# A change to a kernel

A Trainium2 kernel in raw Bass. Each change is traced through the code before it is run; then its result is given, and at the end why.

## The inputs

From the reference program:

~~~python
D_MODEL = 1024
BATCH = 1
SEQ = 512
DEPTH = 1
CHUNK = 64
MIX_WIDTH = D_MODEL
LRU_WIDTH = MIX_WIDTH // 2
ATT_WIDTH = MIX_WIDTH - LRU_WIDTH
LRU_BLOCKS = 8
LRU_BLOCK_W = LRU_WIDTH // LRU_BLOCKS
CONV_W = 4
LRU_C = 8.0
ATT_HEADS = 8
ATT_HEAD_DIM = ATT_WIDTH // ATT_HEADS
Q_BLOCK = 128
D_FF = -(-8 * D_MODEL // (3 * 256)) * 256
IN_COLS = 2 * LRU_WIDTH + 3 * ATT_WIDTH
EPS = 1e-6
CONV_WIDTH = D_MODEL // 2
CONV_GROUPS = 8
CONV_K = 3
ATTN_HEADS = 8
HEAD_DIM = 64
ATTN_WIDTH = ATTN_HEADS * HEAD_DIM
N_BRANCH = 2
FFN_HIDDEN = 2816
FFN_CONV_K = 3
IN_SPLITS = (CONV_WIDTH, CONV_WIDTH, CONV_WIDTH, ATTN_WIDTH, ATTN_WIDTH, ATTN_WIDTH, ATTN_HEADS, N_BRANCH * D_MODEL)
IN_WIDTH = sum(IN_SPLITS)
_drawn_inputs = setup_inputs
def setup_inputs(seed=0):
    out = dict(first_inputs(seed))
    for name, value in second_inputs(seed + 1).items():
        if name != "x":
            out[name + "_2"] = value
    return out
def setup_inputs(seed=0):
    import zlib
    import numpy as np
    out = dict(_drawn_inputs(seed))
    spreads = {}
    factors = {'b_rg': 8.0,
     'b_ig': 8.0,
     'norm_mix_g_2': 2.859,
     'b_gate_2': 8.0,
     'norm_ffn_g_2': 12.461,
     'norm_f_g_2': 7.704}
    for name, (base, spread) in spreads.items():
        noise = np.random.default_rng([zlib.crc32(name.encode()), seed]).standard_normal(out[name].shape)
        drawn = base * np.exp(spread * noise) if base else spread * noise
        out[name] = __import__('jax').numpy.asarray(drawn.astype(out[name].dtype))
    for name, factor in factors.items():
        out[name] = (out[name] * factor).astype(out[name].dtype)
    return out
~~~

## The kernel

This version passes the check below. Parts that the changes do not touch are left out, as marked.

~~~python
from contextlib import ExitStack
import concourse.bass as bass
from concourse import mybir
F32 = mybir.dt.float32
F32R = mybir.dt.float32r
BF16 = mybir.dt.bfloat16
ALU = mybir.AluOpType
ACT = mybir.ActivationFunctionType
P = 128
TOKENS = 512
D = 1024
DC = D // P
TB = TOKENS // P
WIDTH = 512
WC = WIDTH // P
HEADS = 8
HD = WIDTH // HEADS
FF = 2816
FC = FF // P
EPS = 1e-6
SCALE = HD ** -0.5
MASKED = -1e30
SLAB = 2048
COLS_A = SLAB // DC
ROWS_B = SLAB // WIDTH
FFN_STEPS = FF // COLS_A
CAUSAL = sum(TOKENS - P * b for b in range(TB))
KEY_AT = [0, 512, 1024, 896]
QUERY_AT = [896, 1024, 512, 0]
QUERY_ORDER = [3, 2, 0, 1]
ROWS = [("norm_mix", 8), ("norm_ffn", 8), ("norm_final", 8), ("conv_w", 16), ("conv_b", 4), ("b_rg", 4),
        ("b_ig", 4), ("lru_lambda", 4), ("norm_lru_out", 4), ("norm_att_out", 4), ("norm_mix_g_2", 8),
        ("b_gate_2", 16), ("conv_mix_w_2", 12), ("norm_ffn_g_2", 8)]
AT = {}
_n = 0
FIRST_ROWS = ROWS[0][1]
for _name, _rows in ROWS:
    AT[_name] = _n
    _n += _rows
NROWS = _n
TAP_ROWS = 3 * 2 * FC // 2
SLABS = []
def _add(w, kind, k0, nk, c0, nc_):
    SLABS.append((w, kind, k0, nk, c0, nc_))
    return len(SLABS) - 1
def _cols_a(w, c0, n):
    first = len(SLABS)
    for j in range(n // COLS_A):
        _add(w, "A", 0, DC, c0 + j * COLS_A, COLS_A)
    return first
def _down(w):
    first = len(SLABS)
    for half in range(2):
        for k0 in range(0, FC, ROWS_B):
            _add(w, "B", k0, min(ROWS_B, FC - k0), half * WIDTH, WIDTH)
    return first
S_LX = _cols_a("w_in", 0, WIDTH)
S_LG = _cols_a("w_in", WIDTH, WIDTH)
S_Q = _cols_a("w_in", 2 * WIDTH, WIDTH)
S_K = _cols_a("w_in", 3 * WIDTH, WIDTH)
S_V = _add("w_in", "B", 0, ROWS_B, 4 * WIDTH, WIDTH)
_add("w_in", "B", ROWS_B, ROWS_B, 4 * WIDTH, WIDTH)
S_OUT_LRU = _add("w_out", "B", 0, WC, 0, WIDTH)
_add("w_out", "B", 0, WC, WIDTH, WIDTH)
S_OUT_ATT = _add("w_out", "B", WC, WC, 0, WIDTH)
_add("w_out", "B", WC, WC, WIDTH, WIDTH)
S_FFN = len(SLABS)
# ... lines 68 to 70 left out
S_DOWN = _down("w_ffn_out")
F_AT = 6 * WIDTH
# ... lines 73 to 77 left out
S_CC = _cols_a("w_in_2", WIDTH, WIDTH)
S_CIN = _cols_a("w_in_2", 2 * WIDTH, WIDTH)
S_CB = _cols_a("w_in_2", 0, WIDTH)
S_GC = _cols_a("w_in_2", F_AT + HEADS, D)
S_OC2 = _add("w_out_conv_2", "B", 0, WC, 0, WIDTH)
_add("w_out_conv_2", "B", 0, WC, WIDTH, WIDTH)
S_GA = _cols_a("w_in_2", F_AT + HEADS + D, D)
# ... lines 85 to 87 left out
S_UP = len(SLABS)
# ... lines 89 to 92 left out
N_SLABS = len(SLABS)
DOWN_SLABS = (N_SLABS - S_DOWN2) // 2
GROUP = []
# ... lines 96 to 101 left out
def src_count(q):
    return q + 1 - (WC if q >= C_M2 else 0)
def bank_of(g):
    return 4 * (g % 2)
def head_bank(h):
    return 5 - 3 * (h % 2)
def pair_bank(c):
    return c % 2
def _shares_count(g):
    s = GROUP.index(g)
    return s < S_LG or S_Q <= s < S_FFN or S_K2 <= s < S_GC or S_OC2 <= s < S_GA or S_OA2 <= s < S_O2
EVICTED_BEFORE = [sum(_shares_count(k) for k in range(g)) for g in range(GROUP[-1] + 1)]
def freed(g):
# ... lines 115 to 131 left out
    return "evicted", 1 + EVICTED_BEFORE[g]
C_MIX, C_LRU, C_ATT, C_FFN, C_MIX2, C_Z2, C_O2, C_M2, C_UP2 = 0, 8, 12, 16, 24, 32, 36, 40, 48
N_MIX, N_LRU, N_ATT, N_FFN, N_FINAL, N_MIX2, N_FFN2 = range(7)
SQ_FIRST = [0, 8, 12, 16, 24, 25, 40]
SQ_DONE = [8, 12, 16, 24, 39, 40, 48]
RSTD_AT = [0, 1, 2, 0, 1, 2, 0]
TURN = [0, 1, 2, 3, 5, 4, 6]
def two_blocks(nc, t, out):
    with ExitStack() as ctx:
        def sb(name, shape, dt=F32, where=None):
            return (where or ctx).enter_context(nc.sbuf_tensor(name, shape, dt))
        def sem(name):
            return ctx.enter_context(nc.semaphore(name))
        xT = sb("xT", [P, DC, TOKENS])
        raw = sb("raw", [P, 2, SLAB])
        w_hi = sb("w_hi", [P, 2, SLAB], F32R)
        w_lo = sb("w_lo", [P, 2, SLAB], F32R)
        tmp = sb("tmp", [P, 6, TOKENS])
        rstd = sb("rstd", [P, 3, TOKENS])
        acc = tmp[:, 2:4]
        sq = tmp[:, 4:6]
        par = sb("par", [P, NROWS + 2 * TAP_ROWS])
        ident = sb("ident", [P, P])
        ones = sb("ones", [P, P])
        neg_ones = sb("neg_ones", [P, P])
        neg_tri = sb("neg_tri", [P, P])
        ident_bf = sb("ident_bf", [P, P], BF16)
        mask_kq = sb("mask_kq", [P, P], BF16)
        mask_qk = sb("mask_qk", [P, P], BF16)
        small = sb("small", [P, 64])
        decay = sb("decay", [P, WC])
        f_bias = sb("f_bias", [HEADS, 1])
        eps = sb("eps", [P, 2])
        gain_both = sb("gain_both", [P, DC])
        act_scope = ExitStack()
        act_hi = sb("act_hi", [P, DC, TOKENS], F32R, act_scope)
        act_lo = sb("act_lo", [P, DC, TOKENS], F32R, act_scope)
        scope = ExitStack()
        hid_hi = sb("hid_hi", [P, FC, TOKENS], F32R, scope)
        hid_lo = sb("hid_lo", [P, FC, TOKENS], F32R, scope)
        scope.close()
        lx = sb("lx", [P, WC, TOKENS], F32, scope)
        lg = sb("lg", [P, WC, TOKENS], F32, scope)
        xc = sb("xc", [P, WC, TOKENS], F32, scope)
        inner = ExitStack()
        xin = sb("xin", [P, TB, D], F32, inner)
        first_rows = sb("first_rows", [FIRST_ROWS, P], F32, inner)
        rows = sb("rows", [NROWS - FIRST_ROWS, P], F32, inner)
        tap_rows = sb("tap_rows", [TAP_ROWS, 2, P], F32, inner)
        inner.close()
        qT = sb("qT", [P, WC, TOKENS], F32, scope)
        kT = sb("kT", [P, WC, TOKENS], F32, scope)
        v = sb("v", [P, TB, WIDTH], F32, scope)
        yatt = sb("yatt", [P, WC, TOKENS], F32, scope)
        gate_bd = sb("gate_bd", [P, 2, WC, P], F32, inner)
        gate_t = sb("gate_t", [P, 2, TOKENS], F32, inner)
        gate_i = sb("gate_i", [P, 2, TOKENS], F32, inner)
        root_t = sb("root_t", [P, 2, TOKENS], F32, inner)
        lru_rc = sb("lru_rc", [P, TOKENS], F32, inner)
        lru_a = sb("lru_a", [P, TOKENS], F32, inner)
        inner.close()
        stick = sb("stick", [P, 2, CAUSAL], F32, inner)
        soft = sb("soft", [P, 2, CAUSAL], F32, inner)
        att = sb("att", [P, 2, CAUSAL], F32, inner)
        inner.close()
        scope.close()
        m_hi = sb("m_hi", [P, DC, TOKENS], F32R, inner)
        inner.close()
        q2 = sb("q2", [P, WC, TOKENS], F32, scope)
        k2 = sb("k2", [P, WC, TOKENS], F32, scope)
        v2 = sb("v2", [P, TB, WIDTH], F32, scope)
        gc = sb("gc", [P, DC, TOKENS], F32, scope)
        fsum = sb("fsum", [HEADS, 2, TOKENS], F32, inner)
        inner.close()
        ga = sb("ga", [P, DC, TOKENS], F32, scope)
        m_lo = sb("m_lo", [P, DC, TOKENS], F32R, inner)
        inner.close()
        neg_f = sb("neg_f", [P, HEADS, TOKENS], F32, scope)
        conv_p = sb("conv_p", [P, WC, TOKENS], F32, inner)
        conv_u = sb("conv_u", [P, WC, TOKENS], F32, inner)
        inner.close()
        z_hi = sb("z_hi", [P, WC, TOKENS], F32R, inner)
        z_lo = sb("z_lo", [P, WC, TOKENS], F32R, inner)
        inner.close()
        probs = sb("probs", [P, 2, CAUSAL], F32, inner)
        probs_T = tmp[:, 0:5].rearrange("p a n -> p (a n)").rearrange("p (a n) -> p a n", a=2)
        inner.close()
        scope.close()
        act_scope.close()
        xnat = sb("xnat", [P, TB, D], F32, act_scope)
        gain_out = sb("gain_out", [P, D], F32, act_scope)
        junk = sb("junk", [P, WIDTH], F32, act_scope)
        act_scope.close()
        psum = ctx.enter_context(nc.psum_tensor("psum", [P, 8, TOKENS], F32))
        x_in = [sem(f"x_in{b}") for b in range(TB)]
        first_in, row_in = sem("first_in"), sem("row_in")
        bd_in, gain_in = sem("bd_in"), sem("gain_in")
        raw_in = [sem("raw_in0"), sem("raw_in1")]
        ident_zeroed, ident_set, const_set = sem("ident_zeroed"), sem("ident_set"), sem("const_set")
        bd_zeroed = sem("bd_zeroed")
        const_bf = sem("const_bf")
        row_read = sem("row_read")
        par_done, par_ready = sem("par_done"), sem("par_ready")
# ... lines 235 to 240 left out
        src_ready = sem("src_ready")
        act_hi_ready, act_lo_ready = sem("act_hi_ready"), sem("act_lo_ready")
        sq_ready, sq_summed = sem("sq_ready"), sem("sq_summed")
        ssq_done, root_done, rstd_ready = sem("ssq_done"), sem("root_done"), sem("rstd_ready")
        dve_step = sem("dve_step")
        act_step = sem("act_step")
        conv_done, gates_done, gate_read, tanh_done = sem("conv_done"), sem("gates_done"), sem("gate_read"), sem("tanh_done")
        root_t_done, gelu_done = sem("root_t_done"), sem("gelu_done")
        row_turned = sem("row_turned")
        lg_ready = sem("lg_ready")
        lru_scaled = sem("lru_scaled")
        z_done, z_abs, z_log, soft_ready = sem("z_done"), sem("z_abs"), sem("z_log"), sem("soft_ready")
        suffix_done, att_ready, pv_done = sem("suffix_done"), sem("att_ready"), sem("pv_done")
        ffn_gate, ffn_silu = sem("ffn_gate"), sem("ffn_silu")
        ffn_up, ffn_hidden = sem("ffn_up"), sem("ffn_hidden")
        hid_hi_ready, hid_lo_ready = sem("hid_hi_ready"), sem("hid_lo_ready")
        xn_sq, xn_mean = sem("xn_sq"), sem("xn_mean")
        f_abs = sem("f_abs")
        ms2_ready, f_pre, f_exp, f_ln, f_sum = sem("ms2_ready"), sem("f_pre"), sem("f_exp"), sem("f_ln"), sem("f_sum")
        negf_done, negf_ready = sem("negf_done"), sem("negf_ready")
        gate_pre, gate_ready = sem("gate_pre"), sem("gate_ready")
        s_done, s_max, p_exp, p_ready2, pt_done, pt_ready = sem("s_done"), sem("s_max"), sem("p_exp"), sem("p_ready2"), sem("pt_done"), sem("pt_ready")
        pv2_done = sem("pv2_done")
        up_scaled, up_tap, up_conv, up_silu = sem("up_scaled"), sem("up_tap"), sem("up_conv"), sem("up_silu")
        up_mid = sem("up_mid")
# ... lines 266 to 268 left out
        xn_turned, xn_ready, xn_sum, xn_root, xn_out, stored = sem("xn_turned"), sem("xn_ready"), sem("xn_sum"), sem("xn_root"), sem("xn_out"), sem("stored")
        def col(name, j, n=P):
            return par[0:n, AT[name] + j:AT[name] + j + 1]
        def tap_col(tap, chunk):
            return par[:, bass.ds(chunk + (NROWS + tap * 2 * FC), 1)]
        block = ctx.enter_context(nc.Block())
        @block.sync
        def _(sp):
            def load_slab(s, i=None):
                w, kind, k0, nk, c0, nc_ = SLABS[s]
                step = 0 if i is None else i
                if s >= 2 or i is not None:
                    sp.wait_ge(w_lo_ready, s - 1 + 2 * step)
                src = t[w][0].rearrange("(k p) n -> p k n", p=P)[:, k0:k0 + nk]
                src = src[:, :, c0:c0 + nc_] if i is None else src[:, :, bass.ds(i * COLS_A + c0, COLS_A)]
                dst = raw[:, s % 2, 0:nk * nc_].rearrange("p (k n) -> p k n", k=nk)
                sp.dma_start(dst, src).then_inc(raw_in[s % 2], 16)
# ... lines 286 to 326 left out
                sp.dma_start(out_rows[:, b, :], xnat[:, b, :]).then_inc(stored, 16)
            sp.wait_ge(stored, 16 * TB)
        @block.gpsimd
        def _(pool):
            g = nc.gpsimd
            g.memset(ident[:], 0.0).then_inc(ident_zeroed, 1)
            pool.wait_ge(ident_zeroed, 1)
            g.affine_select(out=ident[:], in_=ident[:], compare_op=ALU.not_equal, fill=1.0, base=0,
                            pattern=[[-1, P]], channel_multiplier=1).then_inc(ident_set, 1)
            g.memset(ones[:], 1.0).then_inc(const_set, 1)
            g.memset(eps[:, 0:1], EPS).then_inc(const_set, 1)
            g.memset(eps[:, 1:2], EPS * EPS).then_inc(const_set, 1)
            g.memset(neg_tri[:], -1.0).then_inc(const_set, 1)
            g.memset(tmp[:, 0, 0:2 * P], MASKED).then_inc(const_set, 1)
            g.memset(neg_ones[:], -1.0).then_inc(const_set, 1)
            pool.wait_ge(const_set, 6)
            g.affine_select(out=neg_tri[:], in_=neg_tri[:], compare_op=ALU.is_ge, fill=0.0, base=0,
                            pattern=[[-1, P]], channel_multiplier=1).then_inc(const_set, 1)
            g.affine_select(out=tmp[:, 0, 0:P], in_=tmp[:, 0, 0:P], compare_op=ALU.is_ge, fill=0.0, base=0,
                            pattern=[[-1, P]], channel_multiplier=1).then_inc(const_set, 1)
            g.affine_select(out=tmp[:, 0, P:2 * P], in_=tmp[:, 0, P:2 * P], compare_op=ALU.is_gt, fill=0.0, base=0,
                            pattern=[[1, P]], channel_multiplier=-1).then_inc(const_set, 1)
            pool.wait_ge(const_set, 9)
            pool.wait_ge(ident_set, 1)
            g.tensor_copy(mask_kq[:], tmp[:, 0, 0:P]).then_inc(const_bf, 1)
            g.tensor_copy(mask_qk[:], tmp[:, 0, P:2 * P]).then_inc(const_bf, 1)
            g.tensor_copy(ident_bf[:], ident[:]).then_inc(const_bf, 1)
            n = 0
            for rs in ((N_MIX,), (N_LRU,), (N_ATT,), (N_FFN,), (N_FINAL, N_MIX2), (N_FFN2,)):
                for c in range(4 if rs[0] in (N_LRU, N_ATT) else DC):
                    for r in rs:
                        pool.wait_ge(sq_ready, n + 1)
                        if c == 0:
                            if r >= 2:
                                pool.wait_ge(ssq_done, r - 1)
                            ins = g.tensor_copy(acc[:, r % 2], sq[:, n % 2])
                        else:
                            pool.wait_ge(sq_summed, n)
                            ins = g.tensor_tensor(acc[:, r % 2], acc[:, r % 2], sq[:, n % 2], ALU.add)
                        ins.then_inc(sq_summed, 1)
                        n += 1
                if rs[0] == N_MIX:
                    pool.wait_ge(x_turned, DC)
                    pool.wait_ge(par_done, 2)
                    g.memset(gate_bd[:], 0.0).then_inc(bd_zeroed, 1)
        @block.scalar
        def _(act):
            A = nc.scalar.activation
            state = {"sq": 0}
            def split_w(s, i=None, last=False):
                if s >= N_SLABS:
                    return
                step = 0 if i is None else i
                n = SLABS[s][3] * SLABS[s][5] if i is None else SLAB
                act.wait_ge(raw_in[s % 2], 16 * (s // 2 + 1 + step))
                if s >= 2:
                    act.wait_ge(slab_done, s - 1 + step * 2)
                A(w_hi[:, s % 2, 0:n], raw[:, s % 2, 0:n], ACT.Copy).then_inc(w_hi_ready, 1)
            def square(src, scale=1.0):
                n = state["sq"]
                if n >= 2:
                    act.wait_ge(sq_summed, n - 1)
                A(sq[:, n % 2], src, ACT.Square, scale=scale).then_inc(sq_ready, 1)
                state["sq"] += 1
            def split_act(q, hi, src, gain, free=None):
                act.wait_ge(src_ready, src_count(q))
                if free is not None:
                    act.wait_ge(slab_done, free)
                A(hi, src, ACT.Copy, scale=gain).then_inc(act_hi_ready, 1)
            def root(r, src):
                act.wait_ge(ssq_done, r + 1)
                A(rstd[:, RSTD_AT[r]], src, ACT.Sqrt, bias=eps[:, 0:1],
                  scale=1.0 / (WIDTH if r in (N_LRU, N_ATT) else D)).then_inc(root_done, 1)
            act.dma_start(first_rows[:, :], t[ROWS[0][0]][0].rearrange("(r c) -> r c", c=P)).then_inc(first_in, 16)
            act.wait_ge(par_done, 1)
# ... lines 402 to 415 left out
            for s in range(0, S_V + 1):
# ... lines 417 to 421 left out
                if 2 <= s < 2 + WC:
# ... lines 423 to 425 left out
                    if c >= 2:
                        act.wait_ge(src_ready, C_LRU + c - 1)
                    A(gate_t[:, c % 2], psum[:, b + 2], ACT.Sigmoid, bias=col("b_rg", c)).then_inc(act_step, 1)
                    A(gate_i[:, c % 2], psum[:, b + 3], ACT.Sigmoid, bias=col("b_ig", c)).then_inc(gate_read, 1)
                    act.wait_ge(act_step, c + 1)
                    if c == 0:
# ... lines 432 to 435 left out
                if 4 <= s < 4 + WC:
                    act.wait_ge(src_ready, C_LRU + s - 3)
                    square(lx[:, s - 4])
            root(N_LRU, psum[:, 4])
            nc.scalar.preload_act_table_set("natural_log_exp_and_others")
            def log_part(h):
                z = stick[:, h % 2]
                act.wait_ge(z_done, h + 1)
                b = head_bank(h)
                A(z, psum[:, b:b + 3].rearrange("p b n -> p (b n)")[:, 0:CAUSAL], ACT.Abs).then_inc(z_abs, 1)
                act.wait_ge(z_abs, h + 1)
                A(z, z, ACT.Exp, scale=-1.0).then_inc(act_step, 1)
                act.wait_ge(act_step, WC + h + 1)
                A(z, z, ACT.Ln, bias=1.0).then_inc(z_log, 1)
            def att_operand(c):
                act.wait_ge(src_ready, C_ATT + c + 1)
                square(yatt[:, c])
                split_act(C_ATT + c, act_hi[:, WC + c], yatt[:, c], col("norm_att_out", c), S_V + 2)
            def weights(h):
                act.wait_ge(suffix_done, h + 1)
                if h >= 2:
                    act.wait_ge(pv_done, h - 1)
                b = head_bank(h)
                A(att[:, h % 2], psum[:, b:b + 3].rearrange("p b n -> p (b n)")[:, 0:CAUSAL], ACT.Exp).then_inc(att_ready, 1)
            log_part(0)
            split_w(S_V + 3)
            weights(0)
            for h in range(HEADS):
                if h + 1 < HEADS:
                    log_part(h + 1)
                if h:
                    weights(h)
                if h < WC:
                    act.wait_ge(lru_scaled, h + 1)
                    split_act(C_LRU + h, act_hi[:, h], lx[:, h], col("norm_lru_out", h), S_V + 2)
                if h >= 3 and h % 2:
                    att_operand((h - 3) // 2)
            att_operand(WC - 1)
            for s in range(S_OUT_LRU, S_FFN):
                split_w(s + 2)
                if s == S_OUT_LRU:
                    root(N_ATT, psum[:, 0])
                if s >= S_OUT_ATT:
                    for c in range(4 * (s - S_OUT_ATT), 4 * (s - S_OUT_ATT) + 4):
                        split_act(C_FFN + c, act_hi[:, c], xT[:, c], col("norm_ffn", c), S_OUT_ATT if c < WC else S_FFN)
                        square(xT[:, c])
            root(N_FFN, psum[:, bank_of(GROUP[S_FFN]) + 3])
# ... lines 483 to 492 left out
            for s in range(S_DOWN, S_K2):
                split_w(s + 2)
                half = (s - S_DOWN) // DOWN_SLABS
                if (s - S_DOWN) % DOWN_SLABS == DOWN_SLABS - 1:
                    chunks = range(4 * half, 4 * half + 4)
                    if half == 0:
                        for c in chunks:
                            split_act(C_MIX2 + c, act_hi[:, c], xT[:, c], gain_both[:, c:c + 1], S_DOWN)
                    for c in chunks:
                        if half:
                            split_act(C_MIX2 + c, act_hi[:, c], xT[:, c], gain_both[:, c:c + 1], S_DOWN)
                        square(xT[:, c])
                        square(xT[:, c], col("norm_final", c))
            b = bank_of(GROUP[S_K2])
            act.wait_ge(ms2_ready, 1)
# ... lines 508 to 510 left out
            for s in range(S_K2, S_OA2 - 1):
# ... lines 512 to 524 left out
                if S_GC <= s < S_OC2 or S_GA <= s < S_OA2 - 1:
                    for j in range(2):
                        m = n_gate % DC
                        dst = gc[:, m] if n_gate < DC else ga[:, m]
                        act.wait_ge(gate_pre, n_gate + 1)
                        A(dst, tmp[:, n_gate % 4], ACT.Sigmoid, bias=col("b_gate_2", n_gate)).then_inc(gate_ready, 1)
                        n_gate += 1
                if s in (S_CB, S_CB + 1):
                    for c in range(2 * (s - S_CB), 2 * (s - S_CB) + 2):
                        split_act(C_Z2 + c, z_hi[:, c], conv_u[:, c], 1.0)
            def exps(h):
                for n, i in enumerate(QUERY_ORDER):
                    act.wait_ge(s_max, TB * h + n + 1)
                    part = probs[:, h % 2, QUERY_AT[i]:QUERY_AT[i] + P * (i + 1)]
                    k = 4 * (h % 2) + i
                    A(part, part, ACT.Exp, bias=small[:, 16 + k:17 + k], scale=-1.0, accum_out=small[:, 32 + k:33 + k]).then_inc(p_exp, 1)
            exps(0)
            split_w(S_OA2 + 1)
            for h in range(HEADS):
# ... lines 544 to 546 left out
                b = head_bank(h)
                A(probs_T[:, h % 2], psum[:, b:b + 3].rearrange("p b n -> p (b n)")[:, 0:CAUSAL], ACT.Copy).then_inc(pt_ready, 1)
                if h + 1 < HEADS:
                    exps(h + 1)
                if h >= 2 and h % 2 == 0:
                    c = (h - 2) // 2
                    act.wait_ge(pv2_done, 2 * c + 2)
                    A(act_hi[:, WC + c], psum[:, pair_bank(c)], ACT.Copy).then_inc(act_hi_ready, 1)
            act.wait_ge(pv2_done, HEADS)
            A(act_hi[:, DC - 1], psum[:, pair_bank(WC - 1)], ACT.Copy).then_inc(act_hi_ready, 1)
            act.wait_ge(gate_pre, 2 * DC)
            for m in (DC - 2, DC - 1):
                A(ga[:, m], ga[:, m], ACT.Sigmoid, bias=col("b_gate_2", DC + m)).then_inc(gate_ready, 1)
            for s in range(S_OA2, S_UP):
                split_w(s + 2)
# ... lines 562 to 585 left out
            def square_rows(n):
                b, half = n % TB, n // TB
                act.wait_ge(xn_sum, n + 1)
                if n:
                    act.wait_ge(xn_sq, n)
                A(junk[:, :], xnat[:, b, half * WIDTH:(half + 1) * WIDTH], ACT.Square,
                  accum_out=small[:, 8 + n:9 + n]).then_inc(xn_sq, 1)
# ... lines 593 to 611 left out
        def _(dve):
            V = nc.vector
            steps = {"n": 0, "evicted": 0}
            def mark(ins):
                steps["n"] += 1
                ins.then_inc(dve_step, 1)
            def settle():
                if steps["n"]:
                    dve.wait_ge(dve_step, steps["n"])
                if steps["evicted"]:
                    dve.wait_ge(evicted, steps["evicted"])
            def free(ins):
                steps["evicted"] += 1
                ins.then_inc(evicted, 1)
            def split_w(s, i=None):
                if s >= N_SLABS:
                    return
                step = 0 if i is None else i
                n = SLABS[s][3] * SLABS[s][5] if i is None else SLAB
                dve.wait_ge(w_hi_ready, s + 1 + 2 * step)
                V.tensor_tensor(w_lo[:, s % 2, 0:n], raw[:, s % 2, 0:n], w_hi[:, s % 2, 0:n].bitcast(F32),
                                ALU.subtract).then_inc(w_lo_ready, 1)
            def split_act(q, hi, lo, src, gain=None):
                dve.wait_ge(act_hi_ready, q + 1)
                if gain is None:
                    ins = V.tensor_tensor(lo, src, hi.bitcast(F32), ALU.subtract)
                else:
                    ins = V.scalar_tensor_tensor(lo, src, gain, hi.bitcast(F32), ALU.mult, ALU.subtract)
                ins.then_inc(act_lo_ready, 1)
            def finished(s, i=None):
                dve.wait_ge(slab_done, s + 1 + (0 if i is None else 2 * i))
            def bank(s, m):
                return psum[:, bank_of(GROUP[s]) + m]
            def inverse(r):
                dve.wait_ge(root_done, TURN[r] + 1)
                f = rstd[:, RSTD_AT[r]]
                V.reciprocal(f, f).then_inc(rstd_ready, 1)
                dve.wait_ge(rstd_ready, TURN[r] + 1)
            def R(r):
                return rstd[:, RSTD_AT[r]]
# ... lines 652 to 684 left out
            def conv(c):
                mark(V.tensor_scalar(xc[:, c], lx[:, c], col("conv_w", 3 * WC + c), col("conv_b", c), ALU.mult, ALU.add))
                for d in range(1, 4):
                    settle()
                    ins = V.scalar_tensor_tensor(xc[:, c, d:], lx[:, c, 0:TOKENS - d], col("conv_w", (3 - d) * WC + c),
                                                 xc[:, c, d:], ALU.mult, ALU.add)
                    if d < 3:
                        mark(ins)
                    else:
                        ins.then_inc(conv_done, 1)
            def lru(c):
# ... lines 696 to 710 left out
                dve.wait_ge(gelu_done, c + 1)
                V.tensor_tensor(lx[:, c], lru_rc[:, :], lg[:, c], ALU.mult).then_inc(src_ready, 1)
                dve.wait_ge(src_ready, C_LRU + c + 1)
            inverse(N_MIX)
            for s in range(S_LX, S_V):
                finished(s)
                for j in range(2):
                    c = 2 * (s % 2) + j
                    if s < S_LG:
                        ins = V.tensor_tensor(lx[:, c], bank(s, j), R(N_MIX), ALU.mult)
                    elif s < S_Q:
                        ins = V.tensor_tensor(lg[:, c], bank(s, j), R(N_MIX), ALU.mult)
# ... lines 723 to 740 left out
            dve.wait_ge(row_read, 1)
            finished(S_V)
            split_w(S_V + 2)
            def head_columns(h):
                b = head_bank(h)
                return psum[:, b:b + 3].rearrange("p b n -> p (b n)")[:, 0:CAUSAL]
            def log_part(h):
                dve.wait_ge(z_log, h + 1)
                if h >= 2:
                    dve.wait_ge(suffix_done, h - 1)
                V.scalar_tensor_tensor(soft[:, h % 2], head_columns(h), 0.0, stick[:, h % 2],
                                       ALU.max, ALU.add).then_inc(soft_ready, 1)
            def att_out(c):
                dve.wait_ge(pv_done, 2 * c + 2)
                V.tensor_copy(yatt[:, c], psum[:, pair_bank(c)]).then_inc(src_ready, 1)
            log_part(0)
            finished(S_V + 1)
            for b in range(TB):
                ins = V.tensor_scalar(v[:, b], bank(S_V + 1, b), small[:, 32 + b:33 + b], None, ALU.mult)
            free(ins)
            split_w(S_V + 3)
            for h in range(HEADS):
                if h + 1 < HEADS:
                    log_part(h + 1)
                if h == 0:
                    inverse(N_LRU)
                if h < WC:
                    V.tensor_tensor(lx[:, h], lx[:, h], R(N_LRU), ALU.mult).then_inc(lru_scaled, 1)
                    dve.wait_ge(lru_scaled, h + 1)
                if h >= 2 and h % 2 == 0:
                    att_out((h - 2) // 2)
                if h < WC:
                    split_act(C_LRU + h, act_hi[:, h], act_lo[:, h], lx[:, h], col("norm_lru_out", h))
                if h >= 3 and h % 2:
                    c = (h - 3) // 2
                    split_act(C_ATT + c, act_hi[:, WC + c], act_lo[:, WC + c], yatt[:, c], col("norm_att_out", c))
            att_out(WC - 1)
            split_act(C_ATT + WC - 1, act_hi[:, DC - 1], act_lo[:, DC - 1], yatt[:, WC - 1], col("norm_att_out", WC - 1))
            for s in (S_OUT_LRU, S_OUT_LRU + 1):
                finished(s)
                for m in range(4):
                    c = 4 * (s % 2) + m
                    ins = V.tensor_tensor(xT[:, c], bank(s, m), xT[:, c], ALU.add)
                    mark(ins) if m < 3 else free(ins)
                split_w(s + 2)
            inverse(N_ATT)
            settle()
            for s in (S_OUT_ATT, S_OUT_ATT + 1):
                finished(s)
                for m in range(4):
# ... lines 791 to 796 left out
                    if m:
                        split_act(C_FFN + c - 1, act_hi[:, c - 1], act_lo[:, c - 1], xT[:, c - 1], col("norm_ffn", c - 1))
                split_act(C_FFN + c, act_hi[:, c], act_lo[:, c], xT[:, c], col("norm_ffn", c))
                split_w(s + 2)
            inverse(N_FFN)
            with dve.Fori(0, FFN_STEPS) as i:
                finished(S_FFN, i)
# ... lines 804 to 814 left out
                for j in range(2):
# ... lines 816 to 818 left out
                    V.tensor_tensor(hid_lo[:, at].rearrange("p a n -> p (a n)"), tmp[:, 4 + j],
                                    hid_hi[:, at].rearrange("p a n -> p (a n)").bitcast(F32),
                                    ALU.subtract).then_inc(hid_lo_ready, 1)
                dve.wait_ge(hid_lo_ready, 2 * i + 2)
            for s in range(S_DOWN, S_K2):
# ... lines 824 to 844 left out
            for s in range(S_K2, S_OA2 - 1):
# ... lines 846 to 887 left out
                if s == S_F2:
# ... lines 889 to 891 left out
                    settle()
                    V.tensor_tensor_scan(fsum[:, 0], tmp[0:HEADS, 5], fsum[:, 1], 0.0, ALU.mult, ALU.subtract).then_inc(f_sum, 1)
                if s == S_K2:
                    inverse(N_FINAL)
# ... lines 896 to 924 left out
            def largest(h):
                dve.wait_ge(negf_ready, h + 1)
                if h >= 2:
                    dve.wait_ge(pt_done, h - 1)
                at = 16 + 4 * (h % 2)
                for n, i in enumerate(QUERY_ORDER):
                    dve.wait_ge(s_done, 3 * h + (1, 2, 2, 3)[n])
                    w = P * (i + 1)
                    V.tensor_tensor_reduce(out=probs[:, h % 2, QUERY_AT[i]:QUERY_AT[i] + w],
                                           in0=head_columns(h)[:, QUERY_AT[i]:QUERY_AT[i] + w], in1=neg_f[:, h, 0:w],
                                           scale=-1.0, scalar=3.0e38, op0=ALU.add, op1=ALU.min,
                                           accum_out=small[:, at + i:at + i + 1]).then_inc(s_max, 1)
            def normalise(h):
                at = 32 + 4 * (h % 2)
                for n, i in enumerate(QUERY_ORDER):
                    dve.wait_ge(p_exp, TB * h + n + 1)
                    mark(V.reciprocal(small[:, at + 8 + i:at + 9 + i], small[:, at + i:at + i + 1]))
                    settle()
                    part = probs[:, h % 2, QUERY_AT[i]:QUERY_AT[i] + P * (i + 1)]
                    V.tensor_scalar(part, part, small[:, at + 8 + i:at + 9 + i], None, ALU.mult).then_inc(p_ready2, 1)
            largest(0)
            normalise(0)
# ... lines 947 to 983 left out
            with dve.Fori(0, FFN_STEPS) as i:
# ... lines 985 to 1007 left out
                for j in range(2):
# ... lines 1009 to 1011 left out
                    V.tensor_tensor(hid_lo[:, at].rearrange("p a n -> p (a n)"), tmp[:, j],
                                    hid_hi[:, at].rearrange("p a n -> p (a n)").bitcast(F32),
                                    ALU.subtract).then_inc(hid_lo_ready, 1)
                dve.wait_ge(hid_lo_ready, 2 * i + (FC + 2))
            def add_rows(s, n):
                b, half = n % TB, n // TB
                part = xnat[:, b, half * WIDTH:(half + 1) * WIDTH]
                V.tensor_tensor(part, bank(s, b), part, ALU.add).then_inc(xn_sum, 1)
            for s in range(S_DOWN2, N_SLABS - 2):
                finished(s)
# ... lines 1022 to 1055 left out
        def _(pe):
# ... lines 1057 to 1059 left out
            def wait_freed(g, more=0):
                name, count = freed(g)
                pe.wait_ge(sems[name], count + more)
            def wait_banks(g):
                for k in (g - 1, g - 2):
                    if k >= 0 and bank_of(k) == bank_of(g):
                        wait_freed(k)
                        break
            def wait_w(s, i=None):
                pe.wait_ge(w_lo_ready, s + 1 + (0 if i is None else 2 * i))
            def product(dst, stationary, moving, first, last):
                mm(dst, stationary[0], moving[0], start=first, stop=False)
                mm(dst, stationary[0], moving[1], start=False, stop=False)
                return mm(dst, stationary[1], moving[0], start=False, stop=last)
            def w_part(s, k, c0, n):
                at = k * SLABS[s][5] + c0
                return w_hi[:, s % 2, at:at + n], w_lo[:, s % 2, at:at + n]
            def act_part(chunk, t0=0, n=TOKENS):
                return act_hi[:, chunk, t0:t0 + n], act_lo[:, chunk, t0:t0 + n]
            def slab_a(s, q=None, i=None, part=act_part):
                wait_w(s, i)
                b = bank_of(GROUP[s])
                for k in range(DC):
                    if q is not None:
                        pe.wait_ge(act_lo_ready, q + k + 1)
                    for j in range(SLABS[s][5] // P):
                        ins = product(psum[:, b + j], w_part(s, k, j * P, P), part(k), k == 0, k == DC - 1)
                ins.then_inc(slab_done, 1)
            def slab_b(s, part, q=None, order=(0, 1, 2, 3), before_last=None):
                wait_w(s)
                wait_banks(GROUP[s])
                b = bank_of(GROUP[s])
                if q is not None:
                    pe.wait_ge(act_lo_ready, q + WC)
                for m in order:
                    if m == order[-1] and before_last is not None:
                        before_last()
                    for k in range(WC):
                        ins = product(psum[:, b + m], w_part(s, k, m * P, P), part(k), k == 0, k == WC - 1)
                ins.then_inc(slab_done, 1)
            def slab_v(s, part):
                wait_w(s)
                if part == 0:
                    wait_banks(GROUP[s])
                b = bank_of(GROUP[s])
                for k in range(ROWS_B):
                    for tb in range(TB):
                        ins = product(psum[:, b + tb], act_part(ROWS_B * part + k, tb * P, P), w_part(s, k, 0, WIDTH),
                                      part == 0 and k == 0, part == 1 and k == ROWS_B - 1)
                ins.then_inc(slab_done, 1)
            def sum_squares(r, bank):
                pe.wait_ge(sq_summed, SQ_DONE[r])
                mm(psum[:, bank], ones[:], acc[:, r % 2], start=True, stop=True).then_inc(ssq_done, 1)
            def turn_row(row, bank):
                for tb in range(TB):
                    ins = mm(psum[:, bank, tb:tb + 1], row[:, tb * P:(tb + 1) * P], ident[:, 0:1],
                             start=tb == 0, stop=True, skip_group_check=True)
                ins.then_inc(row_turned, 1)
            def turn_x_in(tb, c):
                return nc.tensor.transpose(psum[:, c, tb * P:(tb + 1) * P], xin[:, tb, c * P:(c + 1) * P], ident[:])
            pe.wait_ge(ident_set, 1)
            pe.wait_ge(first_in, 16)
            nc.tensor.transpose(psum[:, 7, 0:FIRST_ROWS], first_rows[:, :], ident[0:FIRST_ROWS, 0:FIRST_ROWS]).then_inc(par_done, 1)
            for tb in range(TB):
                pe.wait_ge(x_in[tb], 16)
                for c in range(DC):
                    if tb == 0 and c == DC - 1:
                        pe.wait_ge(par_ready, 1)
                    ins = turn_x_in(tb, c)
                    if tb == TB - 1:
                        ins.then_inc(x_turned, 1)
            for s in range(S_V):
                if s == 0:
                    pe.wait_ge(src_ready, 2)
                    pe.wait_ge(const_bf, 3)
                if s == S_Q:
                    pe.wait_ge(evicted, 2)
                wait_banks(GROUP[s])
                slab_a(s, q=C_MIX if s == 0 else None)
                if s == 0:
                    sum_squares(N_MIX, bank_of(0) + 3)
                    pe.wait_ge(row_in, 16 * (len(ROWS) + 2))
                    n = NROWS - FIRST_ROWS
                    nc.tensor.transpose(psum[:, 7, FIRST_ROWS:NROWS], rows[:, :], ident[0:n, 0:n])
                    for j in range(2):
                        ins = nc.tensor.transpose(psum[:, 7, NROWS + j * TAP_ROWS:NROWS + (j + 1) * TAP_ROWS], tap_rows[:, j],
                                                  ident[0:TAP_ROWS, 0:TAP_ROWS])
                    ins.then_inc(par_done, 1)
                if 2 <= s < 2 + WC:
# ... lines 1149 to 1154 left out
                    b = bank_of(GROUP[s])
                    mm(psum[:, b + 2], gate_bd[:, 0, c], xc[:, c], start=True, stop=True)
                    mm(psum[:, b + 3], gate_bd[:, 1, c], xc[:, c], start=True, stop=True).then_inc(gates_done, 1)
            def columns(h, at, n):
                return psum[:, head_bank(h) + at // TOKENS, at % TOKENS:at % TOKENS + n]
            def head_rows(x, h, t0, n):
                p = HD * (h % 2)
                return x[p:p + HD, h // 2, t0:t0 + n]
            def values(h, weights, v_rows):
                p = HD * (h % 2)
                for kb in range(TB):
                    n = TOKENS - kb * P
                    ins = mm(psum[p:p + HD, pair_bank(h // 2), kb * P:TOKENS], v_rows[:, kb, h * HD:(h + 1) * HD],
                             weights[:, h % 2, KEY_AT[kb]:KEY_AT[kb] + n], start=kb == 0, stop=kb == TB - 1,
                             skip_group_check=True)
                return ins
            def scores_kq(h):
                if h >= 2:
                    pe.wait_ge(att_ready, h - 1)
                for kb in (0, 1, 3, 2):
                    n = TOKENS - kb * P
                    dst = columns(h, KEY_AT[kb], n)
                    mm(dst, head_rows(kT, h, kb * P, P), head_rows(qT, h, kb * P, n), start=kb != 3, stop=False,
                       skip_group_check=True)
                    ins = mm(dst[:, 0:P], ident_bf[:], mask_kq[:], start=False, stop=True, skip_group_check=True)
                ins.then_inc(z_done, 1)
            def suffix(h):
                pe.wait_ge(soft_ready, h + 1)
                for kb in (0, 1, 3, 2):
                    for jb in range(kb, TB):
                        n = TOKENS - jb * P
                        ins = mm(columns(h, KEY_AT[kb] + (jb - kb) * P, n), neg_tri[:] if jb == kb else neg_ones[:],
                                 soft[:, h % 2, KEY_AT[jb]:KEY_AT[jb] + n], start=False, stop=True, skip_group_check=True)
                ins.then_inc(suffix_done, 1)
            def values_kq(h):
                pe.wait_ge(att_ready, h + 1)
                if h >= 4 and h % 2 == 0:
                    pe.wait_ge(src_ready, C_ATT + h // 2 - 1)
                values(h, att, v).then_inc(pv_done, 1)
            pe.wait_ge(gate_read, WC)
            turn_row(rstd[:, 0], 7)
            slab_v(S_V, 0)
            wait_freed(GROUP[S_V] - 1)
            sum_squares(N_LRU, 4)
            pe.wait_ge(row_read, 1)
            scores_kq(0)
            slab_v(S_V + 1, 1)
            suffix(0)
            wait_freed(GROUP[S_V])
            pe.wait_ge(root_done, N_LRU + 1)
            scores_kq(1)
            for h in range(1, HEADS):
# ... lines 1207 to 1214 left out
            values_kq(HEADS - 1)
            slab_b(S_OUT_LRU, act_part, q=C_LRU)
            pe.wait_ge(src_ready, C_ATT + WC)
            sum_squares(N_ATT, 0)
# ... lines 1219 to 1261 left out
            for s in list(range(S_K2, S_V2)) + list(range(S_CC, S_OA2 - 1)):
# ... lines 1263 to 1279 left out
                if S_CC <= s < S_CC + HEADS:
# ... lines 1281 to 1284 left out
                    if h >= 2:
                        pe.wait_ge(negf_ready, h - 1)
                    mm(psum[:, bank_of(GROUP[s]) + 3], ident[0:HEADS, h:h + 1].broadcast_to([HEADS, P]), fsum[:, 0], start=True, stop=True).then_inc(negf_done, 1)
            def scores_qk(h):
                if h >= 2:
                    pe.wait_ge(pt_ready, h - 1)
                for i in QUERY_ORDER:
                    n = P * (i + 1)
                    dst = columns(h, QUERY_AT[i], n)
                    mm(dst, head_rows(q2, h, i * P, P), head_rows(k2, h, 0, n), start=i != 0, stop=False,
                       skip_group_check=True)
                    ins = mm(dst[:, i * P:n], ident_bf[:], mask_qk[:], start=False, stop=True, skip_group_check=True)
                    if i != 2:
                        ins.then_inc(s_done, 1)
            def turn_probs(h):
                pe.wait_ge(s_max, TB * (h + 1))
                for n, i in enumerate(QUERY_ORDER):
                    pe.wait_ge(p_ready2, TB * h + n + 1)
                    for kb in range(i + 1):
                        ins = nc.tensor.transpose(columns(h, KEY_AT[kb] + (i - kb) * P, P),
                                                  probs[:, h % 2, QUERY_AT[i] + kb * P:QUERY_AT[i] + (kb + 1) * P], ident[:])
                ins.then_inc(pt_done, 1)
            def values_qk(h):
                pe.wait_ge(pt_ready, h + 1)
                if h >= 4 and h % 2 == 0:
                    pe.wait_ge(act_lo_ready, C_O2 + h // 2 - 1)
                values(h, probs_T, v2).then_inc(pv2_done, 1)
# ... lines 1312 to 1323 left out
            def branch_part(m):
                if m == 1:
                    wait_w(S_OA2)
                    pe.wait_ge(act_lo_ready, C_O2 + WC - 1)
                for k in range(WC - 1):
                    product(psum[:, bank_of(GROUP[S_OA2]) + m], w_part(S_OA2, k, m * P, P), act_part(WC + k), k == 0, False)
# ... lines 1330 to 1367 left out
NAMES = ["x", "norm_mix", "w_in", "conv_w", "conv_b", "w_rg", "b_rg", "w_ig", "b_ig", "lru_lambda", "norm_lru_out",
# ... lines 1369 to 1371 left out
def kernel(**inputs):
# ... lines 1373 to 1377 left out
    for name in NAMES:
        a = np.ascontiguousarray(inputs[name])
        arrays[f"in_{name}"] = a
        tensors[name] = nc.dram_tensor(f"in_{name}", a.shape, mybir.dt.from_np(a.dtype), kind="ExternalInput").ap()
    out = nc.dram_tensor("out", (1, TOKENS, D), F32, kind="ExternalOutput").ap()
# ... lines 1383 to 1386 left out
~~~

## The check

Each version is built for the chip and then run in the instruction-level simulator with its race detector on. The run must end, and the outputs must be finite and agree with the reference within bounds. A version can fail by a data race, a semaphore race, a deadlock, NaN or inf, wrong values, a read of memory that it has not written, or a refusal by the build. The simulator fills memory that was never written with NaN and refuses most reads of bytes that still belong to an earlier tile.

## Change 1, to the kernel above

~~~diff
--- before.py
+++ after.py
@@ -25,7 +25,7 @@
 ROWS_B = SLAB // WIDTH
 FFN_STEPS = FF // COLS_A
 CAUSAL = sum(TOKENS - P * b for b in range(TB))
-KEY_AT = [0, 512, 1024, 896]
+KEY_AT = [512, 128, 1024, 0]
 QUERY_AT = [896, 1024, 512, 0]
 QUERY_ORDER = [3, 2, 0, 1]
 ROWS = [("norm_mix", 8), ("norm_ffn", 8), ("norm_final", 8), ("conv_w", 16), ("conv_b", 4), ("b_rg", 4),
@@ -38,6 +38,7 @@
     AT[_name] = _n
     _n += _rows
 NROWS = _n
+LRU_HEAD = 1
 TAP_ROWS = 3 * 2 * FC // 2
 SLABS = []
 def _add(w, kind, k0, nk, c0, nc_):
@@ -153,8 +154,8 @@
         par = sb("par", [P, NROWS + 2 * TAP_ROWS])
         ident = sb("ident", [P, P])
         ones = sb("ones", [P, P])
-        neg_ones = sb("neg_ones", [P, P])
-        neg_tri = sb("neg_tri", [P, P])
+        neg_ones = sb("neg_ones", [P, P], F32R)
+        neg_tri = sb("neg_tri", [P, P], F32R)
         ident_bf = sb("ident_bf", [P, P], BF16)
         mask_kq = sb("mask_kq", [P, P], BF16)
         mask_qk = sb("mask_qk", [P, P], BF16)
@@ -171,9 +172,11 @@
         hid_lo = sb("hid_lo", [P, FC, TOKENS], F32R, scope)
         scope.close()
         lx = sb("lx", [P, WC, TOKENS], F32, scope)
+        inner = ExitStack()
+        soft_hi = sb("soft_hi", [P, 2, CAUSAL], F32R, inner)
+        inner.close()
         lg = sb("lg", [P, WC, TOKENS], F32, scope)
         xc = sb("xc", [P, WC, TOKENS], F32, scope)
-        inner = ExitStack()
         xin = sb("xin", [P, TB, D], F32, inner)
         first_rows = sb("first_rows", [FIRST_ROWS, P], F32, inner)
         rows = sb("rows", [NROWS - FIRST_ROWS, P], F32, inner)
@@ -193,6 +196,9 @@
         stick = sb("stick", [P, 2, CAUSAL], F32, inner)
         soft = sb("soft", [P, 2, CAUSAL], F32, inner)
         att = sb("att", [P, 2, CAUSAL], F32, inner)
+        inner.close()
+        sb("stick_place", [P, 2, CAUSAL], F32, inner)
+        soft_lo = sb("soft_lo", [P, 2, CAUSAL], F32R, inner)
         inner.close()
         scope.close()
         m_hi = sb("m_hi", [P, DC, TOKENS], F32R, inner)
@@ -250,6 +256,7 @@
         lg_ready = sem("lg_ready")
         lru_scaled = sem("lru_scaled")
         z_done, z_abs, z_log, soft_ready = sem("z_done"), sem("z_abs"), sem("z_log"), sem("soft_ready")
+        soft_hi_ready, soft_lo_ready = sem("soft_hi_ready"), sem("soft_lo_ready")
         suffix_done, att_ready, pv_done = sem("suffix_done"), sem("att_ready"), sem("pv_done")
         ffn_gate, ffn_silu = sem("ffn_gate"), sem("ffn_silu")
         ffn_up, ffn_hidden = sem("ffn_up"), sem("ffn_hidden")
@@ -336,21 +343,22 @@
             g.memset(ones[:], 1.0).then_inc(const_set, 1)
             g.memset(eps[:, 0:1], EPS).then_inc(const_set, 1)
             g.memset(eps[:, 1:2], EPS * EPS).then_inc(const_set, 1)
-            g.memset(neg_tri[:], -1.0).then_inc(const_set, 1)
+            g.memset(tmp[:, 1, 0:2 * P], -1.0).then_inc(const_set, 1)
             g.memset(tmp[:, 0, 0:2 * P], MASKED).then_inc(const_set, 1)
-            g.memset(neg_ones[:], -1.0).then_inc(const_set, 1)
-            pool.wait_ge(const_set, 6)
-            g.affine_select(out=neg_tri[:], in_=neg_tri[:], compare_op=ALU.is_ge, fill=0.0, base=0,
+            pool.wait_ge(const_set, 5)
+            g.affine_select(out=tmp[:, 1, 0:P], in_=tmp[:, 1, 0:P], compare_op=ALU.is_ge, fill=0.0, base=0,
                             pattern=[[-1, P]], channel_multiplier=1).then_inc(const_set, 1)
             g.affine_select(out=tmp[:, 0, 0:P], in_=tmp[:, 0, 0:P], compare_op=ALU.is_ge, fill=0.0, base=0,
                             pattern=[[-1, P]], channel_multiplier=1).then_inc(const_set, 1)
             g.affine_select(out=tmp[:, 0, P:2 * P], in_=tmp[:, 0, P:2 * P], compare_op=ALU.is_gt, fill=0.0, base=0,
                             pattern=[[1, P]], channel_multiplier=-1).then_inc(const_set, 1)
-            pool.wait_ge(const_set, 9)
+            pool.wait_ge(const_set, 8)
             pool.wait_ge(ident_set, 1)
             g.tensor_copy(mask_kq[:], tmp[:, 0, 0:P]).then_inc(const_bf, 1)
             g.tensor_copy(mask_qk[:], tmp[:, 0, P:2 * P]).then_inc(const_bf, 1)
             g.tensor_copy(ident_bf[:], ident[:]).then_inc(const_bf, 1)
+            g.tensor_copy(neg_tri[:], tmp[:, 1, 0:P]).then_inc(const_bf, 1)
+            g.tensor_copy(neg_ones[:], tmp[:, 1, P:2 * P]).then_inc(const_bf, 1)
             n = 0
             for rs in ((N_MIX,), (N_LRU,), (N_ATT,), (N_FFN,), (N_FINAL, N_MIX2), (N_FFN2,)):
                 for c in range(4 if rs[0] in (N_LRU, N_ATT) else DC):
@@ -465,9 +473,10 @@
                     log_part(h + 1)
                 if h:
                     weights(h)
-                if h < WC:
-                    act.wait_ge(lru_scaled, h + 1)
-                    split_act(C_LRU + h, act_hi[:, h], lx[:, h], col("norm_lru_out", h), S_V + 2)
+                if LRU_HEAD <= h < LRU_HEAD + WC:
+                    c = h - LRU_HEAD
+                    act.wait_ge(lru_scaled, c + 1)
+                    split_act(C_LRU + c, act_hi[:, c], lx[:, c], col("norm_lru_out", c), S_V + 2)
                 if h >= 3 and h % 2:
                     att_operand((h - 3) // 2)
             att_operand(WC - 1)
@@ -750,9 +759,15 @@
                     dve.wait_ge(suffix_done, h - 1)
                 V.scalar_tensor_tensor(soft[:, h % 2], head_columns(h), 0.0, stick[:, h % 2],
                                        ALU.max, ALU.add).then_inc(soft_ready, 1)
+                dve.wait_ge(soft_ready, h + 1)
+                V.tensor_copy(soft_hi[:, h % 2, P:], soft[:, h % 2, P:]).then_inc(soft_hi_ready, 1)
+                dve.wait_ge(soft_hi_ready, h + 1)
+                V.tensor_tensor(soft_lo[:, h % 2, P:], soft[:, h % 2, P:], soft_hi[:, h % 2, P:].bitcast(F32),
+                                ALU.subtract).then_inc(soft_lo_ready, 1)
             def att_out(c):
                 dve.wait_ge(pv_done, 2 * c + 2)
                 V.tensor_copy(yatt[:, c], psum[:, pair_bank(c)]).then_inc(src_ready, 1)
+            inverse(N_LRU)
             log_part(0)
             finished(S_V + 1)
             for b in range(TB):
@@ -762,15 +777,14 @@
             for h in range(HEADS):
                 if h + 1 < HEADS:
                     log_part(h + 1)
-                if h == 0:
-                    inverse(N_LRU)
-                if h < WC:
-                    V.tensor_tensor(lx[:, h], lx[:, h], R(N_LRU), ALU.mult).then_inc(lru_scaled, 1)
-                    dve.wait_ge(lru_scaled, h + 1)
+                if LRU_HEAD <= h < LRU_HEAD + WC:
+                    c = h - LRU_HEAD
+                    V.tensor_tensor(lx[:, c], lx[:, c], R(N_LRU), ALU.mult).then_inc(lru_scaled, 1)
+                    dve.wait_ge(lru_scaled, c + 1)
                 if h >= 2 and h % 2 == 0:
                     att_out((h - 2) // 2)
-                if h < WC:
-                    split_act(C_LRU + h, act_hi[:, h], act_lo[:, h], lx[:, h], col("norm_lru_out", h))
+                if LRU_HEAD <= h < LRU_HEAD + WC:
+                    split_act(C_LRU + c, act_hi[:, c], act_lo[:, c], lx[:, c], col("norm_lru_out", c))
                 if h >= 3 and h % 2:
                     c = (h - 3) // 2
                     split_act(C_ATT + c, act_hi[:, WC + c], act_lo[:, WC + c], yatt[:, c], col("norm_att_out", c))
@@ -1131,7 +1145,7 @@
             for s in range(S_V):
                 if s == 0:
                     pe.wait_ge(src_ready, 2)
-                    pe.wait_ge(const_bf, 3)
+                    pe.wait_ge(const_bf, 5)
                 if s == S_Q:
                     pe.wait_ge(evicted, 2)
                 wait_banks(GROUP[s])
@@ -1179,12 +1193,21 @@
                     ins = mm(dst[:, 0:P], ident_bf[:], mask_kq[:], start=False, stop=True, skip_group_check=True)
                 ins.then_inc(z_done, 1)
             def suffix(h):
+                pairs = [(kb, jb) for kb in (0, 1, 3, 2) for jb in range(kb, TB)]
+                def part(kb, jb, source, kind):
+                    n = TOKENS - jb * P
+                    weights = neg_tri if jb == kb else neg_ones
+                    return mm(columns(h, KEY_AT[kb] + (jb - kb) * P, n), weights[:].bitcast(F32) if kind == F32 else weights[:],
+                              source[:, h % 2, KEY_AT[jb]:KEY_AT[jb] + n], start=False, stop=True, skip_group_check=True)
                 pe.wait_ge(soft_ready, h + 1)
-                for kb in (0, 1, 3, 2):
-                    for jb in range(kb, TB):
-                        n = TOKENS - jb * P
-                        ins = mm(columns(h, KEY_AT[kb] + (jb - kb) * P, n), neg_tri[:] if jb == kb else neg_ones[:],
-                                 soft[:, h % 2, KEY_AT[jb]:KEY_AT[jb] + n], start=False, stop=True, skip_group_check=True)
+                for kb, jb in pairs:
+                    if jb == TB - 1:
+                        part(kb, jb, soft, F32)
+                for source, ready in ((soft_hi, soft_hi_ready), (soft_lo, soft_lo_ready)):
+                    pe.wait_ge(ready, h + 1)
+                    for kb, jb in pairs:
+                        if jb < TB - 1:
+                            ins = part(kb, jb, source, F32R)
                 ins.then_inc(suffix_done, 1)
             def values_kq(h):
                 pe.wait_ge(att_ready, h + 1)
~~~

### Trace

1. The hunks, in the diff's order.
 - `KEY_AT` becomes `[512, 128, 1024, 0]`. It is used by `scores_kq`, `suffix`, `values` and `turn_probs`.
 - `LRU_HEAD = 1` is new.
 - `neg_ones` and `neg_tri` become F32R.
 - `soft_hi` ([P,2,1280] F32R, 10240 B) is placed after `lx`, under `lg` and `xc`. `inner` is created earlier.
 - `stick_place` and `soft_lo` are placed after the `stick`/`soft`/`att` close.
 - Semaphores `soft_hi_ready` and `soft_lo_ready` are new.
 - Pool builds -1 in `tmp[:, 1, 0:2 * P]`. `const_set` waits become 5 and 8, and `const_bf` reaches 5.
 - ACT head loop: the LRU operands move from heads 0..3 to heads 1..4.
 - DVE `log_part` adds the hi/lo split, and `inverse(N_LRU)` moves ahead of `log_part(0)`.
 - DVE head loop: the same LRU shift.
 - PE waits `const_bf` 5, and `suffix` is split into F32 and F32R parts.

2. `KEY_AT`: the lengths for kb 0..3 are 512, 384, 256 and 128. The ranges are 512..1024, 128..512, 1024..1280 and 0..128, which tile 0..1280. Keys 3 and 1 now share the first bank. `scores_kq` runs (0, 1, 3, 2) with `start=kb != 3`, so kb 1 clears that bank and kb 3 then finds its bits clear and overwrites. The Trainium skill (PSUM page) gives this as one of its two idioms for groups with disjoint columns. In `suffix`, pair (0,1) writes 640..1024, (1,2) writes 256..512 and (2,3) writes 1152..1280; none crosses a bank. `turn_probs` waits `s_max` at `TB * (h + 1)` before overwriting the scores, so its new columns are free.

3. Constants: the memsets are ones, two of eps, `tmp[:,1]` and `tmp[:,0]`, so five; three selects then bring 8. Both waits match. The copies to `neg_tri` and `neg_ones` come after the wait for 8, and PE waits `const_bf` 5, which needs all five copies. Values -1 and 0 are exact in F32R. Any use of `const_set` or `tmp[:, 1]` in the left-out lines cannot be judged.

4. Does `soft_hi` land on live data? It covers all 8 KiB of `lg` and 2 KiB of `xc`, which is chunk 0. The last printed read of `lg` is `V.tensor_tensor(lx[:, c], lru_rc[:, :], lg[:, c], ALU.mult)`, followed by `dve.wait_ge(src_ready, C_LRU + c + 1)`. The gate matmuls that read `xc` complete before the sigmoids, and PE passes `gate_read` 4 ahead of the heads. `log_part(0)` writes afterwards, with `z_log` depending on those PE steps. The body of `lru` is partly left out, but the printed order closes this.

5. `soft_lo` sits exactly on `soft`, since `stick_place` has the size of `stick`. The STT writes `soft`, the wait on `soft_ready` follows, then the copy to `soft_hi`, the wait on `soft_hi_ready`, then `soft_lo[:, h % 2, P:] = soft - soft_hi` in place. PE reads `soft` only for jb=3, columns 0..128, which the in-place write does not touch. jb 0..2 start at 512, 128 and 1024, all at or beyond P. For h >= 2 the STT waits `suffix_done` h-1, and that increment is on the last `soft_lo` matmul. The Trainium skill (TensorE page) says matmuls complete in program order, so the earlier reads are covered. Each F32R matmul pairs F32R with F32R, and the jb=3 one bitcasts its weights to F32.

6. `inverse(N_LRU)` earlier: DVE waits `root_done` 2. ACT issues `root(N_LRU, psum[:, 4])` before its `log_part(0)`, and DVE's own `log_part(0)` already needed `z_log` 1 from after that root. The move adds no new dependency on a later DVE instruction.

7. LRU shift: does the order of `act_hi_ready` still match the numbers DVE waits for? DVE `split_act(q, ...)` waits `act_hi_ready` q + 1, so ACT must increment in order of q. The mix operands are q = 0..7, then `C_LRU` = 8..11, then `C_ATT` = 12..15. ACT trips are now:
 - h=0: no operand; count 8.
 - h=1: LRU 0; count 9.
 - h=2: LRU 1; count 10.
 - h=3: LRU 2, count 11; then `att_operand((h - 3) // 2)`, ATT 0, count 12.
 - h=4: waits `lru_scaled` 4, then LRU 3, count 13.
 ATT 0 thus comes ahead of LRU 3. With heads 0..3, LRU 3 came at h=3 before ATT 0.

8. DVE by hand.
 - h=1: `log_part(2)`, scales `lx[:, 0]`, `lru_scaled` 1, waits `act_hi_ready` 9: met.
 - h=2: `lru_scaled` 2, `att_out(0)`, waits 10: met. The `c` inside `att_out` is a parameter, so the loop's `c` survives.
 - h=3: `log_part(4)`, `lru_scaled` 3, split of LRU 2 waits 11: met. Then `split_act(C_ATT + c, ...)` with c=0 waits `act_hi_ready` 13.
 ACT has supplied 12 by then. The thirteenth increment is LRU 3 at ACT h=4, behind `act.wait_ge(lru_scaled, c + 1)` with c=3, that is 4.

9. Can `lru_scaled` 4 come from elsewhere? Its only printed increment is the DVE multiply under `LRU_HEAD <= h < LRU_HEAD + WC`, whose fourth trip is h=4, after the blocked split at h=3 on the same in-order queue. Could another `act_hi_ready` increment arrive? The ACT instructions between ATT 0 and LRU 3 are `log_part(5)` and `weights(4)`, which increment `z_abs`, `act_step`, `z_log` and `att_ready` only. The later operands stand behind the same blocked ACT wait. DVE therefore waits for ACT and ACT waits for DVE, with no third party able to release them.

10. Do the steps before the cycle complete? ACT's ATT 0 needs `src_ready` 13: eight mix, four from `lru`, one from `att_out(0)` at DVE h=2. `weights(4)` needs `suffix_done` 5, fed by DVE `log_part(4)` at h=3, issued before the block. ACT may or may not get as far as the `lru_scaled` wait, but nothing on its path raises the count first.

11. Weighing: the bank layout, the overlay of `soft_lo` on `soft`, the placement of `soft_hi` and the constant counts close on the printed lines. The displaced LRU 3 operand gives a certain cycle on every schedule, at head 3 on DVE and head 4 on ACT, before any output is produced. The forecast is a hang.

Verdict before the run: it deadlocks (chance of passing: 3 in 100).

### Result

The version deadlocked.

~~~text
DeadlockException: Deadlock detected!
simulate(): machine quiescent with 41 timeline(s) still parked — deadlock:
  core 0 I-1670: parked on SemWait { wait: SyncWait { sync_type: semaphore, id: 127, ant_name: Some("act_hi_ready"), wait_mode: sem_ge_imm, wait_value: Some(13), wait_reg: None }, receive_overhead_ns: 7 }
  core 0 I-338: parked on SemWait { wait: SyncWait { sync_type: semaphore, id: 129, ant_name: Some("sq_ready"), wait_mode: sem_ge_imm, wait_value: Some(14), wait_reg: None }, receive_overhead_ns: 8 }
  core 0 I-3482: parked on SemWait { wait: SyncWait { sync_type: semaphore, id: 148, ant_name: Some("soft_ready"), wait_mode: sem_ge_imm, wait_value: Some(6), wait_reg: None }, receive_overhead_ns: 29 }
~~~

## Trying a fix

Step 7 found it, and steps 8 and 9 close the cycle: I-1670 is the DVE split of ATT 0 waiting for `act_hi_ready` 13 against 12, because `LRU_HEAD = 1` puts LRU 3 at head 4. `sq_ready` 14 and `soft_ready` 6 are later waits starved by it.

~~~diff
--- before.py
+++ after.py
@@ -39,5 +39,5 @@
     _n += _rows
 NROWS = _n
-LRU_HEAD = 1
+LRU_HEAD = 0
 TAP_ROWS = 3 * 2 * FC // 2
 SLABS = []
~~~

Both loops now handle LRU 0..3 at heads 0..3, so LRU 3 raises `act_hi_ready` to 12 and ATT 0 raises it to 13 in the same trip. `inverse(N_LRU)` already precedes the loop, and `act_hi` still waits for `slab_done` at `S_V + 2`. No space or count changes. The first run did not test the later use of `KEY_AT` by `turn_probs`, and left-out lines using `tmp[:, 1]` remain a small risk. Chance of passing: 88 in 100.

The patched version passed the check.

The run confirms that restoring the order of the operands ends the deadlock and that nothing hidden behind it fails in the simulator; the patched version was not run on a chip. The patch cures the fault and gives up the one-head shift of the LRU operands; the F32R split and the new `KEY_AT` stay. Another place to mend, not run: start the attention operands one head later on ACT and DVE, with their tails adjusted.

## Why change 1 failed

A count names no operand: `split_act` on DVE waits `act_hi_ready` at q + 1, so ACT must raise it in order of q. That rule comes from the code. Before the change, the test `h < WC` finished all four LRU operands by head 3, ahead of the first attention operand.

A chip would hang too (not run): the Trainium skill's TensorE page makes the ScalarE and VectorE queues strict FIFO, and the counts come from the code.

The trace in hindsight. Steps 7 to 9 decided the case and hold.

The patched version keeps the new `KEY_AT`, the constants, the placement of `soft_hi` and `soft_lo` and the earlier `inverse(N_LRU)`, so the closures of steps 2 to 6 stand in the simulator. Step 3 left open the uses of `const_set` and `tmp[:, 1]` in lines left out, and step 4 rested partly on the left-out body of `lru`; the passing run supports both. The trace named no second fault, and the run showed none.

To carry over. When operands that share one counting semaphore are moved to other loop trips, list the producer's increments in their new order against the numbers the consumer waits for, and check that no missing increment depends on an instruction behind that same wait.
